# A change to a kernel

A Trainium2 kernel in raw Bass. Each change is traced through the code before it is run; then its result is given, and at the end why.

## The inputs

From the reference program:

~~~python
D_MODEL = 1024
BATCH = 1
SEQ = 256
DEPTH = 2
N_MIXERS = 4
GROUP_WIDTH = D_MODEL // N_MIXERS
HEADS = 4
HEAD_DIM = GROUP_WIDTH // HEADS
CONV_WIDTH = 3
SGU_CHUNK = 128
GLA_KEY_DIM = HEAD_DIM // 2
GLA_GATE_RANK = 16
GLA_GATE_NORMALIZER = 16.0
LA_CHUNK = 16
D_FF = 2816
N_EXPERTS = 8
TOP_K = 2
D_FF_EXPERT = 3584
N_MOD = 6
N_DENSE_LAYERS = (DEPTH + 1) // 2
N_MOE_LAYERS = DEPTH // 2
EPS = 1e-6
PROJ_SIZES = (
    GROUP_WIDTH, GROUP_WIDTH, GROUP_WIDTH,
    GROUP_WIDTH, GROUP_WIDTH,
    HEADS * GLA_KEY_DIM, HEADS * GLA_KEY_DIM, GROUP_WIDTH,
    GLA_GATE_RANK, GROUP_WIDTH,
    GROUP_WIDTH, GROUP_WIDTH, GROUP_WIDTH, GROUP_WIDTH,
)
IN_PROJ_WIDTH = sum(PROJ_SIZES)
N_EVEN = (DEPTH + 1) // 2
N_ODD = DEPTH // 2
RMS_EPS = 1e-6
GDN_HEADS = 4
GDN_DK = 128
GDN_DV = 128
GDN_QK_W = GDN_HEADS * GDN_DK
GDN_V_W = GDN_HEADS * GDN_DV
GDN_CONV = 4
GDN_CHUNK = 64
POOL_WINDOWS = (2, 4, 8, 16)
POOL_GROUPS = len(POOL_WINDOWS)
POOL_GROUP_W = 128
ATT_DH = 128
def setup_inputs(seed=0):
    out = dict(first_inputs(seed))
    for name, value in second_inputs(seed + 1).items():
        if name != "x":
            out[name + "_2"] = value
    return out
def setup_inputs(seed=0):
    import zlib
    import numpy as np
    out = dict(_drawn_inputs(seed))
    spreads = {}
    factors = {'norm_mix_g': 2.978,
     'norm_ffn_g': 3.814,
     'final_norm_g': 2.713,
     'sgu_norm_g': 8.0,
     'sgu_b': 8.0,
     'gla_b_gate': 6.918,
     'gla_norm_g': 8.0,
     'hgrn_lower_bounds': 5.284,
     'hgrn_norm_g': 8.0,
     'ada_b_2': 3.76,
     'norm_mix_2': 8.0,
     'norm_ffn_2': 6.972,
     'gdn_norm_2': 8.0,
     'pool_scale_2': 2.834,
     'att_q_norm_2': 8.0,
     'att_k_norm_2': 21.583,
     'ffn_conv_b_2': 26.535}
    for name, (base, spread) in spreads.items():
        noise = np.random.default_rng([zlib.crc32(name.encode()), seed]).standard_normal(out[name].shape)
        drawn = base * np.exp(spread * noise) if base else spread * noise
        out[name] = jnp.asarray(drawn.astype(out[name].dtype))
    for name, factor in factors.items():
        out[name] = (out[name] * factor).astype(out[name].dtype)
    return out
~~~

## The kernel

This version passes the check below. Parts that the changes do not touch are left out, as marked.

~~~python
from contextlib import ExitStack
import concourse.bass as bass
import numpy as np
from concourse import mybir
F32 = mybir.dt.float32
F32R = mybir.dt.float32r
ALU = mybir.AluOpType
ACT = mybir.ActivationFunctionType
AX = mybir.AxisListType.X
P = 128
D = 1024
KD = D // P
T = 256
NT = T // P
EPS = 1e-6
SLOT = 2048
COLS = 256
RING = 6
MODS = 6 * KD
MOD_SLOTS = MODS * P // COLS
MOD_GROUP = 3
D_FF = 2816
D_FFE = 3584
EXPERTS = 8
DENSE_CHUNKS = D_FF // COLS
# ... lines 26 to 46 left out
        self.sem, self.names, self.count = sem, names.split(), 0
# ... lines 48 to 53 left out
def ffn_slots(first, chunks):
# ... lines 55 to 58 left out
    return up, down, first, first + 3 * chunks - 1
def slot_order(text):
    order = [int(i) if i.isdigit() else i for i in text.split()]
    assert [i for i in order if i != "m"] == list(range(FIRST_PE))
    return order
FIRST_PE = 12 + D // COLS
# ... lines 65 to 72 left out
def stream_plan(plan):
    at, place = 0, {}
    def put(name, n):
        nonlocal at
        place[name] = at
        at += n
    for n, kind in enumerate(plan):
# ... lines 80 to 85 left out
        if not kind.startswith("first"):
            put(f"out{n}", D // COLS)
        put(f"ffn{n}", 3 * (MOE_CHUNKS if kind == "first1" else DENSE_CHUNKS))
    place["end"] = at
    for n in range(len(plan)):
        put(f"mod{n}", (KD, MOD_SLOTS, 0, MOD_SLOTS)[n])
    place["all"] = at
    return place
# ... lines 94 to 126 left out
    at, out = 0, {}
# ... lines 128 to 131 left out
def build_program(nc, x_in, cond_in, params_in, consts_in, stream_in, out, plan=PLAN):
    place = stream_plan(plan)
    total_slots = place["end"]
# ... lines 135 to 137 left out
    with ExitStack() as ctx:
        def sb(name, shape):
            return ctx.enter_context(nc.sbuf_tensor(name, shape, F32))
        def sem(name):
            return ctx.enter_context(nc.semaphore(name))
        def steps(name, names):
            return Steps(sem(name), names)
        work_n = 16888
        shapes = {"ring": [P, RING, SLOT], "yT": [P, KD, T], "proj": [P, 12, 2, T], "ff_hid": [P, 4, T],
                  "work": [P, work_n], "hT": [P, KD, T],
                  "h_heads": [P, NT * 4 * P + 5 * T]}
        rounded = {}
        with ExitStack() as same_place:
            for name, shape in shapes.items():
                rounded[name] = same_place.enter_context(nc.sbuf_tensor(name + "_rounded", shape, F32R))
        ring = sb("ring", shapes["ring"])
        yT = sb("yT", shapes["yT"])
        proj = sb("proj", shapes["proj"])
        ff_hid = sb("ff_hid", shapes["ff_hid"])
        work = sb("work", shapes["work"])
        cond = sb("cond", [P, D])
        ring_r, yT_r, ff_hid_r, work_r = (rounded[name] for name in ("ring", "yT", "ff_hid", "work"))
        pflat = proj[:, :, :, :].rearrange("p a b t -> p (a b t)")
        pflat_r = rounded["proj"][:, :, :, :].rearrange("p a b t -> p (a b t)")
        hT = sb("hT", shapes["hT"])
        h_heads = sb("h_heads", shapes["h_heads"])
        xT = sb("xT", [P, KD, T])
        consts = sb("consts", [P, const_n])
        params = sb("params", [P, param_n])
        flag = ctx.enter_context(nc.sbuf_tensor("flag", [P, 1], mybir.dt.int32))
        mod = sb("mod", [P, 4 * MODS])
        rstd = sb("rstd", [P, T])
        gain = sb("gain", [P, KD])
        lbs = sb("lbs", [P, 2, 2, 2])
        lbw = sb("lbw", [P, 5, 2])
        ff_silu = sb("ff_silu", [P, 4, T])
        ff_mid = sb("ff_mid", [P, 4, T])
# ... lines 175 to 177 left out
        def bank(i, a=0, b=512):
            if i in banks:
                return banks[i][:, a:b]
            two, half = (mid, i - 2) if i < 4 else (pair, i - 6)
            return two[:, 512 * half + a:512 * half + b]
# ... lines 183 to 190 left out
        def take(n):
            taken[0] += n
            assert taken[0] <= work_n, taken[0]
# ... lines 194 to 213 left out
        gku_tok, hku_tok = h_heads[:, NT * 4 * P + 4 * T:], take(2 * T)
        glow = hk[:, 0, 0:T]
        h_scores = h_heads[:, 0:NT * 4 * P].rearrange("p (t n) -> p t n", t=NT)
        h_osq, h_orn = (h_heads[:, NT * 4 * P + a * 2 * T:NT * 4 * P + (a + 1) * 2 * T] for a in range(2))
# ... lines 218 to 221 left out
        g_osq = ff_hid[:, 0:2, :].rearrange("p a t -> p (a t)")
        g_orn = ff_hid[:, 2:4, :].rearrange("p a t -> p (a t)")
# ... lines 224 to 243 left out
        up_high = [[work_r[:, moe_n + (2 * u + half) * SLOT:moe_n + (2 * u + half + 1) * SLOT] for half in range(2)]
                   for u in range(2)]
        down_high = [work_r[:, moe_n + (4 + u) * SLOT:moe_n + (5 + u) * SLOT] for u in range(2)]
        assert moe_n + 6 * SLOT <= work_n
# ... lines 248 to 266 left out
        poolb = [ff_hid[:, :, :], pflat[:, 5120:6144].rearrange("p (n t) -> p n t", n=4)]
# ... lines 268 to 271 left out
        MT = [half.rearrange("p (t n) -> p t n", t=NT)
              for half in (ff_silu[:, :, :].rearrange("p a t -> p (a t)"), h_heads[:, 0:4 * T])]
# ... lines 274 to 280 left out
        qraw, qsq, qrn = (buf[:, :, :].rearrange("p a t -> p (a t)").rearrange("p (a n) -> p a n", a=2)
                          for buf in (ff_silu, ff_mid, ff_hid))
# ... lines 283 to 289 left out
        att_high = [work_r[:, taken[0] + a * SLOT:taken[0] + (a + 1) * SLOT] for a in range(4)]
        att_x_high = rounded["hT"]
        att_x_low = rounded["h_heads"][:, 0:KD * T].rearrange("p (k t) -> p k t", k=KD)
        assert taken[0] + 4 * SLOT <= work_n
        mod_at = work_n - MOD_SLOTS * COLS - MOD_GROUP * SLOT
        mod_ring = work[:, mod_at:mod_at + MOD_GROUP * SLOT].rearrange("p (b n) -> p b n", b=MOD_GROUP)
        later_cond = work[:, work_n - D:work_n]
        lead_ring = work[:, 0:KD * SLOT].rearrange("p (k n) -> p k n", k=KD)
        assert mod_at >= moe_n, (mod_at, moe_n)
# ... lines 299 to 305 stand in the diff
        first_params, params_here = sem("first_params"), sem("params_here")
        ones_here, consts_here, late_consts = sem("ones_here"), sem("consts_here"), sem("late_consts")
        early_params, early_consts = param_at["conv_w"][0], const_at["lower_expert"][0]
        cond_here, cond_act = sem("cond_here"), steps("cond_act", "cond")
        mod_here = [sem(f"mod_here{b}") for b in range(MOD_GROUP)]
        lead_here = [sem(f"lead_here{k}") for k in range(KD)]
# ... lines 312 to 318 left out
        norm_vec = steps("norm_vec", "gain " + " ".join(f"s{k}" for k in range(KD)))
        shift_act = steps("shift_act", " ".join(f"h{k}" for k in range(KD)))
        proj_act = steps("proj_act", "p")
        ffn_half = sem("ffn_half")
        high_act = steps("high_act", "h")
# ... lines 324 to 329 stand in the diff
        ffn_conv = sem("ffn_conv")
        zero_pool = steps("zero_pool", "zero")
        lb_vec = steps("lb_vec", "max d sum inv lb om")
        lb_act = steps("lb_act", "exp")
        glow_pe = steps("glow_pe", "glow z")
# ... lines 335 to 352 left out
        moe_vec = steps("moe_vec", "copy max neg " + " ".join(f"gt{t} eq{t} low{t} sum{t} rk{t}" for t in range(NT)) +
# ... lines 354 to 356 left out
        for r, (here, used) in enumerate(((weights_here, weights_used), (again_here, sem("again_used")))):
            passes.append(dict(
# ... lines 359 to 370 left out
                hid_low=sem(f"moe_hid_low{r}"),
# ... lines 372 to 391 left out
        gdn_pool = steps("gdn_pool", "w2 w4 w8 w16 count less")
# ... lines 393 to 398 left out
        def slot_k(n):
            return ring[:, n % RING, :].rearrange("p (k n) -> p k n", k=KD)
        def down_k(n):
            return ring[:, n % RING, :].rearrange("p (j n) -> p j n", j=2)
        def ff_slot(first, c):
            return first if isinstance(c, int) and c == 0 else first - 1 + 3 * c
        def ff_down(first, c, chunks):
# ... lines 406 to 413 stand in the diff
            visit(1, 1)
            with eng.Fori(1, chunks // 2) as i:
                for u in range(2):
                    visit(2 * i + u, u)
            if chunks % 2:
                visit(chunks - 1, 0)
        def chunks_of(kind):
            return 0 if kind == "first1" else DENSE_CHUNKS
# ... lines 422 to 426 left out
        for kind in plan:
            mid_before.append(total)
            total += 2 * chunks_of(kind) if kind in ("even", "odd") else 0
        conv_before = [2 * DENSE_CHUNKS * sum(k in ("even", "odd") for k in plan[:n]) for n in range(len(plan))]
        proj_before = [sum({"first0": 12, "first1": 12, "even": 10, "odd": 0}[k] for k in plan[:n])
# ... lines 432 to 437 left out
        def slot_at(n, s):
            return place[f"in{n}"] + (PE_AT[plan[n]][s] if plan[n].startswith("first") else s)
        def out_bank(n, s):
            return bank(s)
        def out_released(n, s):
            return (place[f"in{n}"] + 12 if plan[n].startswith("first") else place[f"out{n}"]) + s + 1
# ... lines 444 to 452 left out
        def norm_gain(n, which):
# ... lines 454 to 458 left out
            return param(("norm_mix_2", "norm_ffn_2")[which], {"even": 0, "odd": 1}[kind], 2)
        moe_first = place[f"ffn{plan.index('first1')}"] if "first1" in plan else 0
# ... lines 461 to 478 left out
        def is_first(e, c=0):
            return isinstance(e, int) and e == 0 and c in (0, 1)
        def is_last(e, c=EXPERT_CHUNKS - 1):
            return isinstance(e, int) and e == EXPERTS - 1 and c == EXPERT_CHUNKS - 1
# ... lines 483 to 487 left out
        def _(sp):
            sp.wait_ge(lead_here[5], 16)
            def load(first, end):
# ... lines 491 to 493 left out
                for n in list(range(first, lo)):
                    if n >= RING:
                        sp.wait_ge(weights_used, n - RING + 1)
                    sp.dma_start(ring[:, n % RING, :], stream_in[n]).then_inc(weights_here[n % RING], 16)
                if hi > lo:
                    with sp.Fori(lo // RING, hi // RING) as i:
                        for r in range(RING):
                            sp.wait_ge(weights_used, (i - 1) * RING + r + 1)
                            sp.dma_start(ring[:, r, :],
                                         stream_in[bass.ds(i * RING + r, 1)].rearrange("a p n -> p (a n)"))\
                              .then_inc(weights_here[r], 16)
                for n in range(hi, end):
                    sp.wait_ge(weights_used, n - RING + 1)
                    sp.dma_start(ring[:, n % RING, :], stream_in[n]).then_inc(weights_here[n % RING], 16)
            def load_mixers(n):
                kind, start = plan[n], place[f"in{n}"]
                order, (m, part) = SLOT_ORDER[kind], MOD_IN[kind]
                for i in range(len(order) + RING):
                    at, before = start + i, i - RING
                    if before < 0:
                        if at >= RING:
                            sp.wait_ge(weights_used, at - RING + 1)
                    elif order[before] == "m":
                        sp.wait_ge(mod_part, parts_before(m) + part + MOD_AT[kind].index(before) + 1)
                    else:
                        sp.wait_ge(weights_used, start + order[before] + 1)
                    sp.dma_start(ring[:, at % RING, :], stream_in[at]).then_inc(weights_here[at % RING], 16)
                return start + len(order) + RING
            if "first1" in plan:
                moe_end = moe_first + 3 * MOE_CHUNKS
                load(load_mixers(0), place["in1"])
                load(load_mixers(1), moe_end)
                with sp.If(more_tokens(sp)):
                    sp.wait_ge(weights_used, moe_end)
                    for n in range(RING):
                        sp.dma_start(ring[:, (moe_first + n) % RING, :], stream_in[moe_first + n])\
                          .then_inc(again_here[(moe_first + n) % RING], 16)
                    with sp.Fori(1, 3 * MOE_CHUNKS // RING) as i:
                        for r in range(RING):
                            sp.wait_ge(passes[1]["used"], (i - 1) * RING + r + 1)
                            sp.dma_start(ring[:, (moe_first + r) % RING, :],
# ... lines 535 to 544 left out
        @block.gpsimd
        def _(pool):
            def first_mixers(l):
                n = firsts[l]
                if l == 0:
                    pool.wait_ge(consts_here, 16)
                    pool.wait_ge(params_here, 16)
                if n:
                    pool.wait_ge(mod_part, parts_before(n + 1))
                else:
                    pool.wait_ge(mod_part, KD)
                pool.memset(gq, 0.0)
                pool.memset(gqe, 0.0).then_inc(*zero_pool.step("zero"))
                pool.tensor_tensor(sgu_w, param("sgu_w", LAYER[plan[firsts[l]]], 2).rearrange("p (h t) -> p h t", h=HEADS),
                                   const("upto").unsqueeze(1).to_broadcast([P, HEADS, P]), ALU.mult)\
                    .then_inc(*sgu_pool.step("w"))
                for m, slot, values in (("h", HI, h_values), ("g", AV, g_values)):
# ... lines 562 to 567 left out
            def even_mixers(n):
# ... lines 569 to 586 left out
                for g in range(4):
                    d = poolb[g % 2][:, g, :]
                    last = pool.tensor_tensor(d, d, poolx[:, g, :], ALU.subtract)
                last.then_inc(*gdn_pool.step("less"))
            def feed_forward(n):
                first, before = place[f"ffn{n}"] + 2, dense_before[n] * SPLITS
# ... lines 593 to 606 stand in the diff
                elif kind == "even":
                    even_mixers(n)
                if kind != "first1":
                    feed_forward(n)
        @block.scalar
        def _(act):
            act.dma_start(params[:, 0:early_params], params_in[:, 0:early_params]).then_inc(first_params, 16)
            act.dma_start(consts[:, 0:P], consts_in[:, 0:P]).then_inc(ones_here, 16)
            act.dma_start(cond[:, :], cond_in[0]).then_inc(cond_here, 16)
            for k in range(KD):
                act.dma_start(lead_ring[:, k, :], stream_in[place["mod0"] + k]).then_inc(lead_here[k], 16)
# ... lines 618 to 626 left out
            act.activation(cond[:, :], cond[:, :], ACT.Silu).then_inc(*cond_act.step("cond"))
            def attention_high(n, s):
                at = place[f"in{n}"] + s
                act.wait_ge(weights_here[at % RING], 16 * (at // RING + 1))
                if s >= 4:
                    act.wait_ge(weights_used, at - 3)
                elif s == 0:
                    act.wait_ge(mod_part, parts_before(n + 1))
                act.activation(att_high[s % 4], ring[:, at % RING, :], ACT.Copy).then_inc(*att_high_act.step("w"))
            def norm(n, which):
# ... lines 637 to 643 left out
                first_high = range(3 if plan[n] == "odd" and which == 0 else 0)
# ... lines 645 to 647 left out
                act.activation(rstd[:, :], bank(4, 0, T), ACT.Sqrt, bias=EPS, scale=1.0 / D)\
# ... lines 649 to 654 left out
                for k in range(KD):
                    act.wait_ge(*norm_vec.at(f"s{k}", u))
                    o = att_x_high if plan[n] == "odd" and which == 0 else hT
# ... lines 658 to 661 left out
            def condition(row):
                act.wait_ge(cond_here, 16 * (cond_act.count + 1))
                act.activation(row, row, ACT.Silu).then_inc(*cond_act.step("cond"))
            def load_modulation(m, group, blocks=range(MOD_GROUP)):
                act.wait_ge(mod_part, group * MOD_GROUP + (parts_before(m) - MOD_GROUP + blocks[-1] + 1))
                for b in blocks:
                    act.dma_start(mod_ring[:, b, :],
                                  stream_in[bass.ds(group * MOD_GROUP + (place[f"mod{m}"] + b), 1)]
                                  .rearrange("a p n -> p (a n)")).then_inc(mod_here[b], 16)
            def evacuate(n, slots, places=4):
                for s in slots:
                    act.wait_ge(weights_used, place[f"in{n}"] + s + 1)
                    act.activation(proj[:, s, :, :], bank(s % places).rearrange("p (a t) -> p a t", a=2), ACT.Copy)\
# ... lines 675 to 683 left out
            def first_mixers(l):
                n = firsts[l]
                act.wait_ge(*glow_pe.at("glow", l))
                act.activation(glow[0:16, :], bank(4, 0, T)[0:16, :], ACT.Copy).then_inc(*gla_act.step("glow"))
# ... lines 688 to 710 left out
                act.activation(gku_tok, bank(5, 0, T), ACT.Copy).then_inc(*la_act.step("kug"))
                evacuate(n, [HG], 2)
                act.wait_ge(*la_pe.at("trh", l))
                act.activation(hku_tok, bank(5), ACT.Copy).then_inc(*la_act.step("kuh"))
# ... lines 715 to 741 left out
            def experts(r):
                m, base = passes[r], (moe_first, 0)[r]
# ... lines 744 to 749 left out
                def high(half, s, e, i, u):
                    act.wait_ge(m["here"][(moe_first + s + half) % RING],
                                e * (16 * EXPERT_ROUNDS) + i * 16 + 16 * ((base + s + half) // RING + 1))
                    act.activation(up_high[u][half], ring[:, (moe_first + s + half) % RING, :], ACT.Copy)\
                       .then_inc(m["up_high"], 1)
# ... lines 755 to 764 left out
                def visit(e):
                    def step(i, u, c):
# ... lines 767 to 769 left out
                        if not is_first(e, c):
                            act.wait_ge(m["used"], g * 3 + (base - 1))
                        act.activation(ff_hid_r[:, u, :], bank(4 + u, 0, T), ACT.Copy).then_inc(m["hid_t"], 1)
                        if two_on:
                            high(0, 3 * u + 5, e, i, u)
                        if c == EXPERT_CHUNKS - 1:
                            if not is_first(e):
                                act.wait_ge(m["scattered"], 2 * e)
                            act.wait_ge(m["hid_low"], g + 1)
                            act.activation(put_back, bank(4 + u, T, 2 * T), ACT.Copy).then_inc(m["backs"], 1)
# ... lines 780 to 787 left out
                        if c == EXPERT_CHUNKS - 1:
                            act.wait_ge(m["used"], base + 3 * MOE_CHUNKS if is_last(e) else g * 3 + (base + 5))
# ... lines 790 to 803 left out
            def even_mixers(n):
# ... lines 805 to 830 left out
                for m in range(8):
                    last = act.activation(vb[:, m * P:m * P + P], pair[:, m * P:m * P + P], ACT.Copy,
                                          scale=beta[:, m:m + 1])
                last.then_inc(*gdn_act.step("vb"))
                for l in range(1, LEVELS):
                    for t in range(NT):
                        act.wait_ge(*gdn_pe.at(f"y{l}{t}", 0))
                        act.activation(Y[:, t, :], bank(t), ACT.Copy).then_inc(*gdn_act.step(f"y{l}{t}"))
                act.wait_ge(*gdn_pe.at("pool", 0))
                for g in range(4):
                    last = act.activation(yT[:, 4 + g, :], pair[:, g * T:g * T + T], ACT.Copy,
# ... lines 842 to 844 left out
                act.activation(vnew[:, 0, :], bank(4), ACT.Copy).then_inc(*gdn_act.step("vn0"))
                act.wait_ge(*gdn_pe.at("w", 0))
                act.activation(wTn, bank(5), ACT.Copy, scale=-1.0).then_inc(*gdn_act.step("w"))
                act.wait_ge(*gdn_pe.at("s1", 0))
                act.activation(S1, bank(4), ACT.Copy).then_inc(*gdn_act.step("S1"))
                act.wait_ge(*gdn_pe.at("v1", 0))
                act.activation(vnew[:, 1, :], bank(5), ACT.Copy).then_inc(*gdn_act.step("vn1"))
# ... lines 852 to 858 left out
            def odd_mixers(n):
# ... lines 860 to 866 left out
                def unit_turned(u):
# ... lines 868 to 872 left out
                    last = act.activation(probT[:, u % 2, 0:a, :], bank(4, 0, a * P).rearrange("p (n m) -> p n m", n=a),
                                          ACT.Copy)
                    if blocks > 4:
                        last = act.activation(probT[:, u % 2, 4:6, :],
                                              bank(5, 0, 2 * P).rearrange("p (n m) -> p n m", n=2), ACT.Copy)
                    last.then_inc(*att_act["turned"].step("turned"))
                def unit_out(u):
                    act.wait_ge(*att_pe["out"].at("out", u))
                    act.activation(yT[:, u // 2, u % 2 * P:u % 2 * P + P], bank(3, 0, P), ACT.Copy)\
                       .then_inc(*att_act["out"].step("out"))
                for hp in range(5):
                    for s in range(9):
                        if hp * 9 + s + 3 < 36:
                            attention_high(n, hp * 9 + s + 3)
                        if hp < 4:
                            at, g, j = place[f"in{n}"] + hp * 9 + s, s // 3, s % 3
                            q = hp * 6 + g * 2 + j
                            act.wait_ge(weights_used, at + 1)
                            if j < 2:
                                if q >= 2:
                                    act.wait_ge(*att_vec["qk"].at("qk", q - 2))
                                act.activation(qraw[:, q % 2, :], bank((hp * 9 + s) % 2), ACT.Copy)
                                act.activation(qsq[:, q % 2, :], bank((hp * 9 + s) % 2), ACT.Square)\
                                   .then_inc(*att_act["sq"].step("sq"))
                            else:
                                if hp >= 2 and g == 0:
                                    act.wait_ge(*att_pe["out"].at("out", 4 * (hp - 1) - 1))
                                act.activation(vtok[:, hp % 2, g, :, :],
                                               bank((hp * 9 + s) % 2).rearrange("p (t d) -> p t d", t=2), ACT.Copy)\
# ... lines 902 to 908 left out
                        if hp >= 1 and s >= 2 and s % 2 == 0:
                            unit_out(4 * (hp - 1) + s // 2 - 1)
                        if hp < 4 and s % 3 < 2:
                            act.wait_ge(*att_pe["ms"].at("ms", q))
                            act.activation(qrn[:, q % 2, :], bank(2), ACT.Sqrt, bias=EPS, scale=1.0 / P)\
# ... lines 914 to 921 stand in the diff
                        if c >= 2:
                            act.wait_ge(weights_used, first + 3 * (c - 1) + w)
# ... lines 924 to 930 stand in the diff
                def visit(c, odd):
                    final = isinstance(c, int) and c == DENSE_CHUNKS - 1
                    if plan[n] == "even" and isinstance(c, int) and c < 2:
                        (load_condition if c == 0 else condition)(later_cond)
                    if n == 0 and final:
                        act.wait_ge(mod_part, parts_before(2))
                        load_condition(cond[:, :])
                    if n + 1 < len(plan) and not isinstance(c, int):
                        load_modulation(n + 1, c - 2)
                    if not final:
                        high(c, odd, 0)
                    if isinstance(c, int) and c == 0:
                        high(c, odd, 1)
# ... lines 944 to 949 stand in the diff
                    for j in range(2):
                        t = base + 2 * c + j
                        b = 2 * odd + j
                        if not isinstance(c, int) or c >= 2:
                            act.wait_ge(ffn_hid, t - 3)
                        if kind in ("even", "odd"):
# ... lines 956 to 958 left out
                        if j == 0:
                            act.wait_ge(ffn_half, base // 2 + c + 1)
                        else:
                            act.wait_ge(weights_used, ff_slot(first, c) + 2)
# ... lines 963 to 982 left out
        def _(pe):
            def mm(o, a, b, start=True, stop=True):
                return pe.matmul(o, lhsT=a, rhs=b, start=start, stop=stop, skip_group_check=True)
            def arrive(at, i=None):
                rounds = at // RING + 1
                pe.wait_ge(weights_here[at % RING], 16 * rounds if i is None else i * 16 + 16 * rounds)
            def product(at, to, src, token_major=False, ready=None, used=1):
                arrive(at)
# ... lines 991 to 999 left out
                last.then_inc(weights_used, used)
            def out_part(n, s, t, ks, first, last):
                at = place[f"out{n}"] + s
                if first and t == 0:
                    arrive(at)
# ... lines 1005 to 1034 left out
            def within_chunks(l, m):
                if m == "g":
                    for tt, b in ((0, 4), (1, 6)):
                        mm(bank(b).rearrange("p (h t) -> p h t", h=4), gk[:, 0, tt * P:tt * P + P],
                           gq[:, :, tt * P:tt * P + P]).then_inc(*la_pe.step(("sa", "sb")[tt] + m))
                    return
                for half, b in ((0, 4), (1, 6)):
                    step, r = ("sa", "sb")[half], slice(64 * half, 64 * half + 64)
# ... lines 1043 to 1265 left out
            def odd_mixers(n):
                first = place[f"in{n}"]
                def project_split(s, to, token_major):
                    pe.wait_ge(*att_low_vec.at("w", s))
                    high, low = (w.rearrange("p (k n) -> p k n", k=KD)
# ... lines 1271 to 1279 left out
                    last.then_inc(weights_used, 1)
# ... lines 1281 to 1338 left out
            def late_out(n, s):
                if plan[n] == "even":
# ... lines 1341 to 1344 left out
                    last.then_inc(weights_used, 1)
# ... lines 1346 to 1378 left out
            def experts(r):
                m, base = passes[r], (moe_first, 0)[r]
                def gather(e):
                    pe.wait_ge(m["picks"], e + 1)
                    if isinstance(e, int) and e == 0:
# ... lines 1384 to 1387 left out
                    elif not (isinstance(e, int) and e == 1):
# ... lines 1389 to 1394 left out
                def up(half, s, g, u):
                    pe.wait_ge(m["up_low"], 2 * g + (half + 1))
                    low, high = (w.rearrange("p (k n) -> p k n", k=4)
                                 for w in (ring_r[:, (moe_first + s + half) % RING, :], up_high[u][half]))
                    for k in range(4):
                        d = 4 * half + k
                        mm(bank(2 + u), gathered_high[:, d, :], high[:, k, :], half == 0 and k == 0, False)
                        mm(bank(2 + u), gathered_high[:, d, :], low[:, k, :], False, False)
                        last = mm(bank(2 + u), gathered_low[:, d, :], high[:, k, :], False, half == 1 and k == 3)
# ... lines 1404 to 1416 left out
                def visit(e):
                    def step(i, u, c):
# ... lines 1419 to 1428 left out
                        if not is_first(e, c):
                            pe.wait_ge(m["hid_low"], g - 1)
# ... lines 1431 to 1448 left out
                        pe.wait_ge(m["hid_low"], g + 1)
                        if c == 0 and not is_first(e):
                            pe.wait_ge(m["outs"], e)
                        for b in range(2):
                            for j in range(2):
                                hid_high, hid_low = (ff_hid_r[:, a, j * P:j * P + P] for a in (u, 2 + u))
                                high, low = (w[:, j * D + b * 512:j * D + b * 512 + 512]
                                             for w in (down_high[u], ring_r[:, at, :]))
                                mm(bank(b), hid_high, high, c == 0 and j == 0, False)
                                mm(bank(b), hid_high, low, False, False)
                                last = mm(bank(b), hid_low, high, False, c == EXPERT_CHUNKS - 1 and j == 1)
# ... lines 1460 to 1466 left out
                up(1, 0, 0, 0)
                each_expert(pe, visit)
                scatter(EXPERTS - 1, 0)
                scatter(EXPERTS - 1, 1)
            def feed_forward(n, kind):
# ... lines 1472 to 1480 stand in the diff
                    return mm(o, w[1], x[0], False, stop)
                def up(c, i=None):
                    at = ff_slot(first, c)
                    if c == 1:
                        pe.wait_ge(*low_pool.at("h", dense_before[n]))
                    for w in range(2):
                        if c == 0:
                            arrive(at + w)
                        else:
                            parts = [p.rearrange("p (k n) -> p k n", k=KD) for p in split_here(c, w, i)]
                        for j in range(2):
                            b = 4 + 2 * (c % 2) + j
                            if c >= 2 and w == 0:
                                t = base + 2 * c + j - 3
                                pe.wait_ge(ffn_hid, t if i is None else i * 4 + t)
                            o = bank(b, w * T, w * T + T)
                            for k in range(KD):
# ... lines 1498 to 1501 left out
                                              k == KD - 1)
                                else:
                                    last = mm3(o, [p[:, k, j * P:j * P + P] for p in parts],
                                               (h_high[:, k, :], h_low[:, k, :]), k == 0, k == KD - 1)
                            if w == 1 and j == 0:
# ... lines 1507 to 1523 stand in the diff
                up(0)
                for c in range(2):
                    up(c + 1)
                    down(c)
                with pe.Fori(0, (chunks - 1) // 2 - 1) as i:
# ... lines 1529 to 1531 left out
                for c in range(2 * ((chunks - 1) // 2), chunks - 1):
                    up(c + 1)
                    down(c)
                down(chunks - 1, final=True)
# ... lines 1536 to 1555 left out
        def _(dve):
            def tt(o, a, b, op):
                return dve.tensor_tensor(o, a, b, op)
# ... lines 1559 to 1562 left out
            def dot(slot, row, column):
                for h in range(2):
                    half = slot[:, h * D:h * D + D]
# ... lines 1566 to 1568 left out
            def lead_parts(slots):
                for k in slots:
                    dve.wait_ge(lead_here[k], 16)
                    dot(lead_ring[:, k, :], cond[:, :], lambda h: mod[:, 2 * k + h:2 * k + h + 1])
            def mod_parts(m, group, blocks):
                row = cond[:, :] if plan[m].startswith("first") else later_cond
                if not plan[m].startswith("first"):
                    dve.wait_ge(*cond_act.at("cond", 2))
                for b in blocks:
                    dve.wait_ge(mod_here[b], group * 16 + 16 * (KD * (m // 2) + 1))
                    dot(mod_ring[:, b, :], row,
                        lambda h: mod[:, bass.ds(group * (2 * MOD_GROUP) + (m * MODS + 2 * b + h), 1)])
            def later_part(l, count=1):
                n, (m, part) = firsts[l], MOD_IN[plan[firsts[l]]]
                if l:
                    dve.wait_ge(*cond_act.at("cond", 1))
                for _ in range(count):
                    j = later_done[l]
                    later_done[l] += 1
                    at, a = place[f"in{n}"] + MOD_AT[plan[n]][j], m * MODS + 2 * (part + j)
                    dve.wait_ge(weights_here[at % RING], 16 * (at // RING + 1))
                    dot(ring[:, at % RING, :], cond[:, :], lambda h: mod[:, a + h:a + h + 1])
# ... lines 1591 to 1602 left out
            def attention_low(n, s):
                at = (place[f"in{n}"] + s) % RING
                dve.wait_ge(*att_high_act.at("w", s))
                tt(ring_r[:, at, :], ring[:, at, :], f32(att_high[s % 4]), ALU.subtract)\
                    .then_inc(*att_low_vec.step("w"))
            def attention_input_low(n, k):
                dve.wait_ge(*shift_act.at(f"h{k}", 2 * n))
                stt(att_x_low[:, k, :], yT[:, k, :], mod_columns(n, 0)[:, k:k + 1], f32(att_x_high[:, k, :]),
                    ALU.add, ALU.subtract).then_inc(*att_x_vec.step(f"h{k}"))
# ... lines 1612 to 1639 left out
            def lower_bounds():
# ... lines 1641 to 1644 left out
                tt(lbw[:, 2, :], raw[:, 1, :], lbw[:, 0, :], ALU.subtract).then_inc(*lb_vec.step("d"))
# ... lines 1646 to 1656 left out
            def running(vec, l, run, log, dist, w):
# ... lines 1658 to 1664 left out
                tt(d[1], c[:, :, LA - 1:LA].to_broadcast(shape), c, ALU.subtract).then_inc(*vec.step("dist"))
# ... lines 1666 to 1679 left out
            def states(l, m, state, decay):
                dve.wait_ge(*la_row.at(f"{m}7", l))
                for c in range(1, NCH):
                    tt_, j, odd = (c - 1) // 8, (c - 1) // 2 % 4, (c - 1) % 2
# ... lines 1684 to 1703 left out
            def first_mixers(l):
# ... lines 1705 to 1723 left out
                stt(gz, gz, 0.0, gt, ALU.min, ALU.subtract).then_inc(*gla_vec.step("min"))
# ... lines 1725 to 1800 left out
            def router(n):
# ... lines 1802 to 1810 left out
                for t in range(NT):
# ... lines 1812 to 1816 left out
                    tt(rk_eq, rk_eq, lower, ALU.mult).then_inc(*moe_vec.step(f"low{t}"))
                    dve.wait_ge(*moe_vec.at(f"low{t}", 0))
# ... lines 1819 to 1843 left out
            def experts(r):
# ... lines 1845 to 1853 left out
                def low(half, s, g, u):
                    at = (moe_first + s + half) % RING
                    dve.wait_ge(m["up_high"], 2 * g + (half + 1))
                    tt(ring_r[:, at, :], ring[:, at, :], f32(up_high[u][half]), ALU.subtract).then_inc(m["up_low"], 1)
# ... lines 1858 to 1862 left out
                def hidden_low(g, u):
                    dve.wait_ge(m["hid_t"], g + 1)
                    tt(ff_hid_r[:, 2 + u, :], bank(4 + u, 0, T), f32(ff_hid_r[:, u, :]), ALU.subtract)\
                        .then_inc(m["hid_low"], 1)
                def tokens_low(e):
                    for b in range(2):
                        dve.wait_ge(m["tokens_high"], 2 * e + (b + 1))
                        tt(gathered_low[:, 4 * b:4 * b + 4, :], bank(6 + b).rearrange("p (k m) -> p k m", k=4),
                           f32(gathered_high[:, 4 * b:4 * b + 4, :]), ALU.subtract).then_inc(m["tokens"], 1)
# ... lines 1872 to 1926 left out
            def even_mixers(n):
# ... lines 1928 to 1959 left out
                tt(kdf, pair[:, P - 1:8 * P:P], gccol, ALU.subtract).then_inc(*v.step("dd"))
# ... lines 1961 to 2016 left out
                for t in range(NT):
                    dve.wait_ge(*gdn_pe.at(f"y0{t}", 0))
                    tt(by_head(X[:, t, :]), ident, by_head(bank(t)), ALU.subtract).then_inc(*v.step(f"x0{t}"))
                    dve.wait_ge(*gdn_mask.at(f"m0{t}", 0))
                    tt(by_head(XT[:, t, :]), ident, by_head(MT[0][:, t, :]), ALU.subtract).then_inc(*v.step(f"xt0{t}"))
                after("xt01")
                masks(2)
                for l in range(1, LEVELS):
                    for t in range(NT):
                        if l < LEVELS - 1:
                            dve.wait_ge(*gdn_pe.at(f"zx{l}{t}", 0))
                            after(f"x{l - 1}{t}")
                            tt(X[:, t, :], X[:, t, :], bank(2 + t), ALU.subtract).then_inc(*v.step(f"x{l}{t}"))
                        dve.wait_ge(*gdn_pe.at(f"zt{l}{t}", 0))
                        after(f"xt{l - 1}{t}")
                        tt(XT[:, t, :], XT[:, t, :], bank(4 + t), ALU.subtract).then_inc(*v.step(f"xt{l}{t}"))
# ... lines 2033 to 2087 left out
            def out_update(n):
                g = mod_columns(n, 2)
                dve.wait_ge(*mod_ready(n))
                for s in range(4):
                    if plan[n] == "first1":
                        later_part(1, (4, 2, 2, 0)[s])
                    dve.wait_ge(weights_used, out_released(n, s))
# ... lines 2095 to 2098 left out
            def feed_forward(n, kind):
                base, first, chunks = tiles_before[n], place[f"ffn{n}"], chunks_of(kind)
                convolved = kind in ("even", "odd")
                def visit(c, odd):
                    late = not isinstance(c, int) or c >= 2
                    def up_here(j):
                        if j == 0:
                            dve.wait_ge(ffn_half, base // 2 + c + 1)
                        else:
                            dve.wait_ge(weights_used, ff_slot(first, c) + 2)
                    if convolved:
# ... lines 2110 to 2114 left out
                        for back in range(3):
                            if back:
                                dve.wait_ge(ffn_conv, conv_before[n] + 2 * c + back)
                            for j in range(2):
                                b = 2 * odd + j
                                if back == 0:
                                    up_here(j)
                                    if late:
                                        dve.wait_ge(ffn_silu, base + 2 * c + j - 3)
                                    last = ts(ff_mid[:, b, :], bank(4 + b, 0, T), col(wa, 3, 3 * j + 2),
                                              col(ba, 1, j), ALU.mult, ALU.add)
                                else:
                                    last = stt(ff_mid[:, b, back:T], bank(4 + b, 0, T - back),
                                               col(wa, 3, 3 * j + 2 - back), ff_mid[:, b, back:T], ALU.mult, ALU.add)
                                if back == 2:
# ... lines 2130 to 2143 stand in the diff
                    if d < 6:
                        dve.wait_ge(ffn_out, 3 * sum(k != "first1" for k in plan[:n]) + d // 2 + 1)
                    else:
                        dve.wait_ge(weights_used, first + 3 * chunks)
                    stt(xT[:, d, :], bank(d // 2, d % 2 * T, d % 2 * T + T), g[:, d:d + 1], xT[:, d, :],
# ... lines 2149 to 2151 left out
            dve.wait_ge(*cond_act.at("cond", 0))
# ... lines 2153 to 2181 left out
def column_slots(w, first=0, last=None):
    w = w[:, first:last]
    return w.reshape(KD, P, w.shape[1] // COLS, COLS).transpose(2, 1, 0, 3).reshape(-1, P, SLOT)
def row_slots(w):
    return w.reshape(w.shape[0] // COLS, 2, P, D).transpose(0, 2, 1, 3).reshape(-1, P, SLOT)
def columns(v):
    return np.asarray(v).reshape(-1, P).T
def lay_stream(a, plan):
    place = stream_plan(plan)
    stream = np.empty((place["all"], P, SLOT), np.float32)
    def put(at, slots):
        stream[at:at + len(slots)] = slots
    mods = {"first0": ("w_ada", 0), "first1": ("w_ada", 1), "even": ("ada_w_2", 0), "odd": ("ada_w_2", 1)}
    at_mod = [np.asarray(a[mods[k][0]][mods[k][1]]) for k in plan]
    for n, kind in enumerate(plan):
        rows = row_slots(at_mod[n].T)
        if n != 2:
            put(place[f"mod{n}"], rows[:KD] if n == 0 else rows)
        at = place[f"in{n}"]
        layer = 1 if kind in ("first1", "odd") else 0
# ... lines 2202 to 2210 left out
        elif kind == "even":
# ... lines 2212 to 2214 left out
            put(place[f"out{n}"], column_slots(a["ev_w_out_2"][0]))
        else:
            w = a["od_w_in_2"][0]
            for hp in range(ATT_HEADS // 2):
                for s in range(9):
                    c = s * D + hp * COLS
                    put(at + hp * 9 + s, column_slots(w, c, c + COLS))
            put(place[f"out{n}"], column_slots(a["od_w_out_2"][0]))
        at = place[f"ffn{n}"]
# ... lines 2224 to 2230 left out
        chunks = sum(w1.shape[1] // COLS for w1, _, _ in experts)
        c = 0
        for w1, w3, w2 in experts:
            w1, w3, w2 = column_slots(w1), column_slots(w3), row_slots(w2)
# ... lines 2235 to 2298 left out
~~~

## The check

Each version is built for the chip and then run in the instruction-level simulator with its race detector on. The run must end, and the outputs must be finite and agree with the reference within bounds. A version can fail by a data race, a semaphore race, a deadlock, NaN or inf, wrong values, a read of memory that it has not written, or a refusal by the build. The simulator fills memory that was never written with NaN and refuses most reads of bytes that still belong to an earlier tile.

## Change 1, to the kernel above

~~~diff
--- before.py
+++ after.py
@@ -299,7 +299,10 @@
         w_high = [work_r[:, 0:SLOT], work_r[:, SLOT:2 * SLOT], pflat_r[:, 0:SLOT], pflat_r[:, 2 * SLOT:3 * SLOT]]
         h_high = yT_r
         h_low = pflat_r[:, SLOT:2 * SLOT].rearrange("p (k t) -> p k t", k=KD)
-        assert mod_at >= 2 * SLOT
+        ff_down_high = [work_r[:, mod_at + (MOD_GROUP + u) * SLOT:mod_at + (MOD_GROUP + 1 + u) * SLOT] for u in range(2)]
+        assert mod_at >= 2 * SLOT and mod_at + (MOD_GROUP + 2) * SLOT <= work_n - D
+        ff_hid_high, ff_hid_low = (rounded["h_heads"][:, a * 4 * T:(a + 1) * 4 * T].rearrange("p (b t) -> p b t", b=4)
+                                   for a in range(2))
         weights_here = [sem(f"weights_here{i}") for i in range(RING)]
         weights_used = sem("weights_used")
         x_here, stored = sem("x_here"), sem("stored")
@@ -324,6 +327,7 @@
         low_pool = steps("low_pool", "h")
         split_high = sem("split_high")
         split_low = sem("split_low")
+        hid_high, hid_low = sem("hid_high"), sem("hid_low")
         ffn_mid = sem("ffn_mid")
         ffn_silu = sem("ffn_silu")
         ffn_hid = sem("ffn_hid")
@@ -406,8 +410,9 @@
             return first + 3 * chunks - 1 if isinstance(c, int) and c == chunks - 1 else first + 4 + 3 * c
         def f32(ap):
             return ap.bitcast(F32)
-        SPLITS = 2 * (DENSE_CHUNKS - 1)
-        PAIR_SPLITS = 4
+        SPLITS = 3 * (DENSE_CHUNKS - 1) + 1
+        PAIR_SPLITS = 6
+        split_buffers = [w_high[0], w_high[1], ff_down_high[0], w_high[2], w_high[3], ff_down_high[1]]
         dense_before = [sum(k != "first1" for k in plan[:n]) for n in range(len(plan))]
         def each_chunk(eng, chunks, visit):
             visit(0, 0)
@@ -593,14 +598,15 @@
                 pool.wait_ge(*high_act.at("h", dense_before[n]))
                 pool.tensor_tensor(h_low, hT[:, :, :], f32(h_high[:, :, :]), ALU.subtract)\
                     .then_inc(*low_pool.step("h"))
-                def low(r, q):
-                    at = (first + r // 2 * 3 + r % 2) % RING
+                def low(r, q, high):
+                    at = (first + r) % RING
                     pool.wait_ge(split_high, q + (before + 1))
-                    pool.tensor_tensor(ring_r[:, at, :], ring[:, at, :], f32(w_high[r]), ALU.subtract)\
+                    pool.tensor_tensor(ring_r[:, at, :], ring[:, at, :], f32(high), ALU.subtract)\
                         .then_inc(split_low, 1)
                 with pool.Fori(0, SPLITS // PAIR_SPLITS) as i:
                     for r in range(PAIR_SPLITS):
-                        low(r, i * PAIR_SPLITS + r)
+                        low(r, i * PAIR_SPLITS + r, split_buffers[r])
+                low(0, SPLITS - 1, ff_down_high[0])
             for n, kind in enumerate(plan):
                 if kind.startswith("first"):
                     first_mixers(firsts.index(n))
@@ -914,8 +920,8 @@
                                .then_inc(*att_act["root"].step("root"))
             def feed_forward(n, kind):
                 base, first = tiles_before[n], place[f"ffn{n}"]
-                def high(c, odd, w):
-                    at = 3 * odd + w + 2
+                def high(c, odd, w, final=False):
+                    at = 3 * odd + (0 if final else w) + 2
                     rounds = (first + at) // RING + 1
                     if isinstance(c, int):
                         act.wait_ge(weights_here[(first + at) % RING], 16 * (rounds + (c - odd) // 2))
@@ -924,7 +930,7 @@
                     else:
                         act.wait_ge(weights_here[(first + at) % RING], (c - odd) * 8 + 16 * rounds)
                         act.wait_ge(weights_used, c * 3 + (first + w - 3))
-                    act.activation(w_high[2 * odd + w], ring[:, (first + at) % RING, :], ACT.Copy)\
+                    act.activation(split_buffers[3 * odd + w], ring[:, (first + at) % RING, :], ACT.Copy)\
                        .then_inc(split_high, 1)
                 act.wait_ge(*shift_act.at("h7", 2 * n + 1))
                 act.activation(h_high[:, :, :], hT[:, :, :], ACT.Copy).then_inc(*high_act.step("h"))
@@ -944,6 +950,12 @@
                     tiles(c, odd)
                     if not (isinstance(c, int) and c == 0) and not final:
                         high(c, odd, 1)
+                    act.wait_ge(ffn_hid, base + 2 * c + 2)
+                    if not isinstance(c, int) or c >= 2:
+                        act.wait_ge(weights_used, c * 3 + (first - 1))
+                    act.activation(ff_hid_high[:, 2 * odd:2 * odd + 2, :], ff_hid[:, 2 * odd:2 * odd + 2, :], ACT.Copy)\
+                       .then_inc(hid_high, 1)
+                    high(c, odd, 2, final)
                     if n == 0 and final:
                         condition(cond[:, :])
                 def tiles(c, odd):
@@ -1472,9 +1484,10 @@
                 chunks, first, base = chunks_of(kind), place[f"ffn{n}"], tiles_before[n]
                 splits = dense_before[n] * SPLITS
                 def split_here(c, w, i):
-                    q = splits + 2 * (c - 1) + w + 1
+                    r = 3 * (c - 1) + w
+                    q = splits + r + 1
                     pe.wait_ge(split_low, q if i is None else i * PAIR_SPLITS + q)
-                    return w_high[2 * ((c - 1) % 2) + w], ring_r[:, (first + 3 * c - 1 + w) % RING, :]
+                    return split_buffers[r % PAIR_SPLITS], ring_r[:, (first + 2 + r) % RING, :]
                 def mm3(o, w, x, start, stop):
                     mm(o, w[0], x[0], start, False)
                     mm(o, w[0], x[1], False, False)
@@ -1507,17 +1520,19 @@
                                 last.then_inc(ffn_half, 1)
                         last.then_inc(weights_used, 1)
                 def down(c, i=None, final=False):
-                    at = ff_down(first, c, chunks)
-                    arrive(at, i)
-                    w2 = down_k(at)
-                    t = base + 2 * c + 2
-                    pe.wait_ge(ffn_hid, t if i is None else i * 4 + t)
+                    r = SPLITS - 1 if final else 3 * c + 2
+                    q = splits + r + 1
+                    pe.wait_ge(split_low, q if i is None else i * PAIR_SPLITS + q)
+                    parts = [p.rearrange("p (j n) -> p j n", j=2)
+                             for p in (ff_down_high[c % 2], ring_r[:, (first + 2 + r) % RING, :])]
+                    t = dense_before[n] * DENSE_CHUNKS + c + 1
+                    pe.wait_ge(hid_low, t if i is None else i * 2 + t)
                     for j in range(2):
                         b = 2 * (c % 2) + j
                         for d in range(KD):
-                            last = mm(bank(d // 2, d % 2 * T, d % 2 * T + T), w2[:, j, d * P:d * P + P],
-                                      ff_hid[:, b, :], i is None and c == 0 and j == 0 and d % 2 == 0,
-                                      final and j == 1)
+                            last = mm3(bank(d // 2, d % 2 * T, d % 2 * T + T), [p[:, j, d * P:d * P + P] for p in parts],
+                                       (ff_hid_high[:, b, :], ff_hid_low[:, b, :]),
+                                       i is None and c == 0 and j == 0 and d % 2 == 0, final and j == 1)
                             if final and j == 1 and d in (1, 3, 5):
                                 last.then_inc(ffn_out, 1)
                     last.then_inc(weights_used, 1)
@@ -2130,14 +2145,23 @@
                                     last.then_inc(ffn_mid, 1)
                             if back < 2:
                                 last.then_inc(ffn_conv, 1)
+                    def leave_low():
+                        dve.wait_ge(hid_high, c + (dense_before[n] * DENSE_CHUNKS + 1))
+                        tt(ff_hid_low[:, 2 * odd:2 * odd + 2, :], ff_hid[:, 2 * odd:2 * odd + 2, :],
+                           f32(ff_hid_high[:, 2 * odd:2 * odd + 2, :]), ALU.subtract).then_inc(hid_low, 1)
                     for j in range(2):
                         b = 2 * odd + j
                         dve.wait_ge(ffn_silu, base + 2 * c + j + 1)
                         if late:
                             dve.wait_ge(weights_used, first + 3 * c - 1)
+                            dve.wait_ge(hid_low, c + (dense_before[n] * DENSE_CHUNKS - 1))
                         tt(ff_hid[:, b, :], bank(4 + b, T, 2 * T), ff_silu[:, b, :], ALU.mult).then_inc(ffn_hid, 1)
                     if n + 1 < len(plan) and not isinstance(c, int):
-                        mod_parts(n + 1, c - 2, range(MOD_GROUP))
+                        mod_parts(n + 1, c - 2, range(1))
+                        leave_low()
+                        mod_parts(n + 1, c - 2, range(1, MOD_GROUP))
+                    else:
+                        leave_low()
                 each_chunk(dve, chunks, visit)
                 g = mod_columns(n, 5)
                 for d in range(KD):
~~~

### Trace

1. Hunks in order.
 - Hunk 1 adds `ff_down_high` (two `SLOT` views of `work_r` above `mod_ring`) and `ff_hid_high`/`ff_hid_low` (F32R views of `h_heads`).
 - Hunk 2 adds semaphores `hid_high`, `hid_low`.
 - Hunk 3 sets `SPLITS`, `PAIR_SPLITS`, `split_buffers`.
 - Hunk 4 makes Pool's `low` walk every ring slot, plus one last call.
 - Hunks 5 to 7 (ACT): `high` gains w=2 and `final`; each visit gains a copy of `ff_hid` to `ff_hid_high`.
 - Hunks 8 and 9 (PE): `split_here` is renumbered; `down` becomes three products into banks 0 to 3.
 - Hunk 10 (DVE): `leave_low`, a `hid_low` wait before writing `ff_hid`, and `mod_parts` cut in two.

2. Addresses. `MOD_SLOTS` = 48·128/256 = 24, so `mod_at` = 16888 − 6144 − 6144 = 4600. `mod_ring` is 4600–10744, `ff_down_high[0]` 10744–12792, `[1]` 12792–14840, and `later_cond` starts at 15864. The new assert reads 14840 <= 15864, so it holds. `h_heads` has 1024 + 1280 = 2304 columns and the two halves take 2048. No allocation grows.

3. Split numbering, 11 chunks. `SPLITS` = 31. ACT visit c copies slots first+2+3c, first+3+3c and first+4+3c. The first two are `ff_slot` of chunk c+1 and its neighbour; the third is `ff_down` of c. Visit 10 makes only the final copy: odd=0, at=2, rounds plus 5 turns, which is slot first+32, the last down slot. Its buffer is `split_buffers[2]` = `ff_down_high[0]`. Pool makes 31//6 = 5 trips, r = 0..29, then `low(0, 30, ff_down_high[0])` on ring slot (place+2)%6. PE's final `down` has r=30, slot (first+32)%6, `ff_down_high[10 % 2]`. All three agree.

4. PE trips. `down(0)` has r=2 and waits for split 3; `down(1)` has r=5, buffer `ff_down_high[1]`. A middle trip c=2, i=1 means chunk 4: r=8+6=14=3·4+2, and `hid_low` wait 2+3=5, correct for chunk 4. `split_here(1,0)` gives buffer 0; c=2 gives r=3, buffer 3 (`w_high[2]`). Lines 1529 to 1531 are left out, but the other loop arithmetic fits c=2,3 and four trips.

5. Can ACT overwrite a split buffer still in use? PE order is up(0), up(1), down(0), up(2), down(1), and so on; `weights_used` after down(c−2) is first+3c−1. `high` with w=2 waits first+3(c−1)+2, the same number, and the loop form c·3+(first+2−3) equals it. For w=0 and w=1 the counts are 3c−3 and 3c−2, the ends of up(c−1)'s two halves. For the final copy the wait is first+29, after down(8), the last reader of `ff_down_high[0]`. Covered.

6. `down` lost `arrive(at, i)`. Does the ring slot have a writer ordered before PE's read? ACT waits `weights_here`, then increments `split_high`; Pool waits for that, subtracts in place and increments `split_low`; PE waits for that. SP reloads only after `weights_used`. The chain holds without `arrive`.

7. Hidden tiles. DVE writes `ff_hid` for c after `hid_low` reaches dense·11+c−1, which is `leave_low(c−2)`; that one waited for ACT's `hid_high` of c−2, so both readers are finished. DVE's own read-after-write in `leave_low` runs through `ffn_hid`, ACT, then `hid_high`, a semaphore path, which matters because the Trainium skill's VectorE page says program order alone does not make a same-engine read safe. `ff_hid_high` is rewritten after first+3c−1, hence after down(c−2). `ff_hid_low` is rewritten after `dve.wait_ge(weights_used, first + 3 * c - 1)`. All ordered.

8. Is there a wait cycle? ACT visit c issues w0, tiles and w1, then waits for `ffn_hid` of c. DVE needs `ffn_silu` from those tiles, already issued, and down(c−2), whose `hid_low` came two visits back. PE's up(c+1) needs splits issued before that wait. DVE's `leave_low` waits for `hid_high` of its own visit, which ACT reaches without needing the later `mod_parts`; ACT's next `load_modulation` needs that whole group, and DVE completes it after `hid_high`. In visit 10, `parts_before(2)` needs DVE visit 9, which needs `hid_high` of 9, already issued. No cycle.

9. Accumulation. `mm3` passes `start` to its first product only, at c=0, j=0, even d. On the PSUM page `first_mm` clears the bits of the whole bank; the odd half then finds them clear and overwrites, and later products add. Stop falls at the final j=1, and `ffn_out` sits on the last product of d=1,3,5. DVE reads banks 0 to 2 after those counts, and bank 3 after `weights_used` reaches `first + 3 * chunks`.

10. Operands. `tt` and the ACT copies write F32R views; PE reads F32R for both sides. GpSimd touches SBUF only. The PE names `hid_high, hid_low` inside `experts` are locals of the expert step and do not touch the semaphores.

11. Who else uses 10744–14840 around the dense block? At its start, the first write follows `ffn_hid` of chunk 0, after the mixers' results were consumed. At its end, down(9) and down(10) read both buffers late. Pool's next `pool.memset(gq, 0.0)` waits `mod_part` at `parts_before(n + 1)`, which is reached in DVE visit 9, before down(10). If `gq`, `gqe` or `sgu_w` lay in that range, this would race. Their placement is in left-out lines, so nothing printed puts them there.

12. The other candidate is `attention_high(n, 0)`, writing `att_high` in `work_r` from `taken[0]`. It is called from `norm`, near lines 645 to 647, left out. If the square pass over `xT` comes before it, DVE's update of d=7, which waits `first + 3 * chunks`, orders it after down(10). The printed lines show neither order.

13. `h_heads` afterwards: `attention_input_low` writes `att_x_low` after `shift_act`, which depends on the norm of the updated `xT`. down(10) is finished by then.

14. Weighing: every printed count, buffer and order closes. The riskiest new access is PE's late read of `ff_down_high` against the next layer's early writes into `work`; for the attention weights, the line that would close it is `dve.wait_ge(weights_used, first + 3 * chunks)` through the norm. Should it fail, a data race there is the likeliest kind. The forecast is a pass, with that hidden placement as the doubt.

Verdict before the run: it passes the check (chance of passing: 64 in 100).

### Result

The version failed with a data race.

~~~text
RaceCondition: Single-core race (core 0)
WRITE(h_heads_rounded) without proper synchronization with prior op READ(hT) which is Pool instruction #13, but this WRITE is only synchronized with Pool instructions through #12.
Prior Instruction I-583 :  PL TensorTensor wait:S[high_act]>=1 out=[dt.float32r@proj_rounded_set+2048:[[6144, 128], [1, 2048]]] in=[dt.float32@hT_set:[[2048, 128], [1, 2048]], dt.float32@yT_rounded_set:[[2048, 128], [1, 2048]]] op=AluOpType.subtract  update:S[low_pool]++1
Current Instruction I-886 : ACT Activation wait:S[ffn_hid]>=2 out=[dt.float32r@h_heads_rounded_set:[[2304, 128], [1, 512]]] in=[dt.float32@ff_hid_set:[[1024, 128], [1, 512]], 0, 1, 0] func=ActivationFunctionType.Copy  update:S[hid_high]++1
~~~

## Trying a fix

ACT's I-886 copies hidden chunk 0 into `ff_hid_high`, holding only `ffn_hid` >= 2. Pool's I-583, instruction #13, may still be reading `hT` to make `h_low`; only Pool through #12 is ordered. The F32R views are laid without `cond`. The fp32 tensors put its 1024 columns before `hT`, so `rounded["h_heads"]` columns 0–1023 are `hT` columns 1024–2047, and 1024–2047 are `h_heads` 0–1023. The change's `ff_hid_high, ff_hid_low` pair uses both ranges. PE's up(0) precedes `ffn_hid`; Pool's subtraction does not. A place outside `hT` would repair it; so, for this pair, would a `low_pool` wait. Moving only the high half to `work_r` 14840–15864 also keeps the next norm's unprinted scratch clear of PE's last reads. The low half keeps its bytes.

~~~diff
--- before.py
+++ after.py
@@ -301,7 +301,8 @@
         h_low = pflat_r[:, SLOT:2 * SLOT].rearrange("p (k t) -> p k t", k=KD)
         ff_down_high = [work_r[:, mod_at + (MOD_GROUP + u) * SLOT:mod_at + (MOD_GROUP + 1 + u) * SLOT] for u in range(2)]
-        assert mod_at >= 2 * SLOT and mod_at + (MOD_GROUP + 2) * SLOT <= work_n - D
-        ff_hid_high, ff_hid_low = (rounded["h_heads"][:, a * 4 * T:(a + 1) * 4 * T].rearrange("p (b t) -> p b t", b=4)
-                                   for a in range(2))
+        hid_at = mod_at + (MOD_GROUP + 2) * SLOT
+        assert mod_at >= 2 * SLOT and hid_at + 4 * T <= work_n - D
+        ff_hid_high = work_r[:, hid_at:hid_at + 4 * T].rearrange("p (b t) -> p b t", b=4)
+        ff_hid_low = rounded["h_heads"][:, 4 * T:8 * T].rearrange("p (b t) -> p b t", b=4)
         weights_here = [sem(f"weights_here{i}") for i in range(RING)]
         weights_used = sem("weights_used")
~~~

The high half no longer touches `hT`, so I-583 has nothing to race with. The space closes exactly: 14840 + 1024 = 15864, where `later_cond` starts. The first three attention buffers end by 14840, since `taken[0]` is at most 8696. The doubt is the next first mixers' memsets of `gq` and `gqe`, which can run before down(10); their unprinted place may overlap this range or `ff_down_high`. No count changes. Chance of passing: 66 in 100.

The patched version failed with a data race.

~~~text
RaceCondition: Single-core race (core 0)
WRITE(work) without proper synchronization with prior op READ(work_rounded) which is DVE instruction #270, but this WRITE is only synchronized with DVE instructions through #269.
Prior Instruction I-12453 : DVE TensorTensor wait:S[hid_high]>=11 out=[dt.float32r@h_heads_rounded_set+1024:[[2304, 128], [1, 512]]] in=[dt.float32@ff_hid_set:[[1024, 128], [1, 512]], dt.float32@work_rounded_set+14840:[[16888, 128], [1, 512]]] op=AluOpType.subtract  update:S[hid_low]++1
Current Instruction I-622 :  PL TensorTensor out=[dt.float32@work_set+14640:[[16888, 128], [1, 512]]] in=[dt.float32@params_set+1304:[[3725, 128], [1, 512]], dt.float32@consts_set+384:[[4418, 128], [0, 4], [1, 128]]] op=AluOpType.mult  update:S[sgu_pool]++1
~~~

### A second try, on top of the first

The first fault is gone; the new place of `ff_hid_high` brings this one. Pool's I-622 writes `sgu_w` at `work` 14640–15151. DVE's I-12453, #270, is `leave_low` of chunk 10 in the first dense block (`hid_high` >= 11) and reads 14840–15351. Before its writes `first_mixers` waits for `mod_part`, complete after DVE's visit 9, so only #269 is covered. `sgu_w` also overlaps `ff_down_high[1]`, ending at 14840, which down(9) reads with no wait by Pool on it: the change's own slip. One wait for the last down product covers both, since down(10) follows down(9) and waits for `hid_low` of #270. Its count is `place[f"in{n}"]`, the end of the dense slots. `attention_high` has the same `mod_part` wait at s=0; an overlap there is likely, so it gets the same wait.

~~~diff
--- before.py
+++ after.py
@@ -558,4 +558,5 @@
                 if n:
                     pool.wait_ge(mod_part, parts_before(n + 1))
+                    pool.wait_ge(weights_used, place[f"in{n}"])
                 else:
                     pool.wait_ge(mod_part, KD)
@@ -640,4 +641,5 @@
                 elif s == 0:
                     act.wait_ge(mod_part, parts_before(n + 1))
+                    act.wait_ge(weights_used, place[f"in{n}"])
                 act.activation(att_high[s % 4], ring[:, at % RING, :], ACT.Copy).then_inc(*att_high_act.step("w"))
             def norm(n, which):
~~~

Both waits use the count that DVE already awaits as `first + 3 * chunks`, so it is reached exactly at down(10). PE needs nothing from Pool's next mixers or from ACT's next norm to get there: every split and hidden copy was issued before, so no wait cycle appears. The remaining doubt is another early writer of `work` or `h_heads` in left-out lines, or a wrong value further on. Chance of passing: 79 in 100.

The patched version passed the check.

The run confirms the two moves together; the patched version was not run on a chip. It cures both overlaps and gives up letting `gq` and `gqe` be cleared during the last down products. The ACT wait, likely extra order, guesses at left-out placements and is not proven alone. The first try's remark that its move keeps the next norm's scratch clear also rests on left-out lines, and no run shows it. "so only #269 is covered" is false: `mod_part` reaches visit 9; #269, chunk 10's second gating, is covered through `ffn_hid`, `split_high` and Pool's last `low`.

## Why change 1 failed

Two names that share bytes need an order between their users wherever one of them writes. The Trainium skill's overview page calls unsynchronised concurrent access to the same memory a real hazard. Before the change the dense block wrote nothing through the rounded `h_heads` in the printed lines, so Pool's late read of `hT` needed no wait on ACT in visit 0; its `low_pool` is awaited only at `if c == 1:` on PE. A chip could be harmed: should ACT win, part of `h_low` is computed from hidden values (not run).

The second fault falls under the same rule at the end of the block: a wait protects only what is ordered before its count. `mod_part` was enough for `mod_ring`, whose last reader is DVE's dot product. It says nothing of the last down products or of the last subtraction, which the change and the first try placed in `work` above that ring.

The trace in hindsight. Step 2 went wrong. "`h_heads` has 1024 + 1280 = 2304 columns and the two halves take 2048" checked size, not which bytes the rounded name covers. The printed `shapes` dictionary and the `sb(...)` calls show `cond` inserted, a shift of `D` = 1024 columns. Step 7 then closed "All ordered" after comparing the hidden tiles only with their own writers and readers. Step 13 examined only later users of `h_heads`. No step asked who still reads plain `hT` when visit 0 writes. Step 14's "every printed count, buffer and order closes" is therefore false.

Step 11 named the right doubt about `sgu_w`, though its placement lines are left out. The first try's run placed `sgu_w` at `work` 14640, so its first 200 columns lie in `ff_down_high[1]`. Pool's last `low` reaches back only to down(8), through the final copy's wait, so down(9) was unordered in the change itself. No run reported that pair, and the patched version orders it. The run places neither `gq` nor `gqe`. Step 12's suspicion is unproved: the patched version adds an ACT wait there.

To carry over. When a change gives an aliased view a new writer, add up both allocation sequences to find which plain tensor the view really covers, then look for an order against each other read or write of those bytes that may still be running. Do the same at the end of the block for whoever takes the bytes next.
